# A change to a kernel

A Trainium2 kernel in raw Bass. Each change is traced through the code before it is run; then its result is given, and at the end why.

## The inputs

From the reference program:

~~~python
D_MODEL = 1024
BATCH = 1
SEQ = 512
DEPTH = 2
CHUNK = 64
Q_BLOCK = 128
EPS = 1e-6
NEG = -1e30
FOX_HEADS = 4
FOX_DIM = 64
DIFF_HEADS = 4
DIFF_QK = 64
DIFF_V = 2 * DIFF_QK
MLA_HEADS = 4
MLA_NOPE = 64
MLA_ROPE = 32
MLA_V = 64
MLA_Q_RANK = 256
MLA_KV_RANK = 128
ROPE_THETA = 10000.0
D_FF = 2816
CONV_W = 3
MIX_WIDTH = FOX_HEADS * FOX_DIM + DIFF_HEADS * DIFF_V + MLA_HEADS * MLA_V
IN_SIZES = (FOX_HEADS * FOX_DIM, FOX_HEADS * FOX_DIM, FOX_HEADS * FOX_DIM, FOX_HEADS,
            DIFF_HEADS * 2 * DIFF_QK, DIFF_HEADS * 2 * DIFF_QK, DIFF_HEADS * DIFF_V,
            MLA_Q_RANK, MLA_KV_RANK, MLA_ROPE)
IN_COLS = sum(IN_SIZES)
GRID_W = 64
CTX_LEN = 256
N_MIXERS = 4
F32 = jnp.float32
ML_HEADS = 4
ML_DK = 256
ML_DV = 512
ML_QK = ML_HEADS * ML_DK
ML_INNER = ML_HEADS * ML_DV
ML_CHUNK = 64
ML_SPLITS = (ML_QK, 2 * ML_QK, 2 * ML_QK + ML_INNER, 2 * ML_QK + 2 * ML_INNER, 2 * ML_QK + 3 * ML_INNER)
ML_PROJ = 2 * ML_QK + 3 * ML_INNER + 4 * ML_HEADS
def setup_inputs(seed=0):
    out = dict(first_inputs(seed))
    for name, value in second_inputs(seed + 1).items():
        if name != "x":
            out[name + "_2"] = value
    return out
def setup_inputs(seed=0):
    import zlib
    import numpy as np
    out = dict(_drawn_inputs(seed))
    spreads = {}
    factors = {'diff_norm_g': 3.795,
     'q_norm_g': 8.0,
     'kv_norm_g': 8.0,
     'ln2_g': 2.869,
     'conv_b': 2.844,
     'final_g': 2.731,
     'ada_b_2': 4.021,
     'norm_g_2': 8.0,
     'ml_head_g_2': 8.0,
     'at_q_g_2': 8.0,
     'at_k_g_2': 8.0,
     'at_sink_2': 8.0}
    for name, (base, spread) in spreads.items():
        noise = np.random.default_rng([zlib.crc32(name.encode()), seed]).standard_normal(out[name].shape)
        drawn = base * np.exp(spread * noise) if base else spread * noise
        out[name] = __import__('jax').numpy.asarray(drawn.astype(out[name].dtype))
    for name, factor in factors.items():
        out[name] = (out[name] * factor).astype(out[name].dtype)
    return out
~~~

## The kernel

This version passes the check below. Parts that the changes do not touch are left out, as marked.

~~~python
from contextlib import ExitStack
import math
import numpy as np
import concourse.bass as bass
from concourse import mybir
F32 = mybir.dt.float32
F32R = mybir.dt.float32r
ALU = mybir.AluOpType
ACT = mybir.ActivationFunctionType
AX_X = mybir.AxisListType.X
P = 128
D = 1024
KT = D // P
T = 512
TC = 256
TA = T + TC
NT = T // P
NA = TA // P
DEPTH = 2
EPS = 1e-6
NEG = -1e30
D_FF = 2816
FT = D_FF // P
FF_CHUNKS = [8, 8, 6]
SLOTS = 5
SPLIT_SLOTS = 3
SLOT = 1024
FQ, FK, FV, FG = 0, 256, 512, 768
DQ, DK, DV = 772, 1284, 1796
CQ, CKV, KR = 2308, 2564, 2692
ML_H, ML_DK, ML_DV = 4, 256, 512
ML_T = 2 * 1024
ML_O, ML_Z, ML_G = ML_T + 2048, ML_T + 4096, ML_T + 6144
AT_H, AT_KV = 16, 4
ROW0 = {0: 0, 1: 32}
def weight_jobs():
    jobs = []
    def add(key, src, layer, k0, kn, cols):
        jobs.append((key, src, layer, k0, kn, cols))
    for l in range(DEPTH):
# ... lines 41 to 49 left out
            add(("wo", l, j), "w_o", l, 0, KT, [(256 * j, 256)])
        for j in range(FT):
            add(("up", l, j), "w_up", l, 0, KT, [(256 * j, 256)])
            if j < 12:
                add(("ada", l, j), "ada_w_2", l, 0, KT, [(256 * j, 256)])
        for j in range(4):
            for c in range(3):
                add(("dn", l, j, c), "w_down", l, sum(FF_CHUNKS[:c]), FF_CHUNKS[c], [(256 * j, 256)])
# ... lines 58 to 66 left out
            add(("oz", j), "ml_w_in_2", 0, 0, KT, [(ML_O + 128 * j, 128), (ML_Z + 128 * j, 128)])
        for j in range(4):
            add(("mo", f, j), "ml_w_out_2", 0, 8 * f, 8, [(256 * j, 256)])
    for j in range(4):
        add(("aq", j), "at_w_in_2", 0, 0, KT, [(256 * j, 256)])
    for j in range(2):
        add(("akv", j), "at_w_in_2", 0, 0, KT, [(1024 + 256 * j, 256)])
    for j in range(4):
        add(("az", j), "at_w_in_2", 0, 0, KT, [(1536 + 256 * j, 256)])
    for j in range(4):
        add(("ao", j), "at_w_out_2", 0, 0, KT, [(256 * j, 256)])
    return jobs
PLAIN = ("ada", "uq", "ukv")
def weight_units(jobs):
    units, of, split = [], {}, 0
    for n, (key, src, layer, k0, kn, cols) in enumerate(jobs):
        w = sum(c for _, c in cols)
        parts = [kn] if kn * w <= SLOT else [kn // 2, kn - kn // 2]
        of[key], k = [], k0
        for kk in parts:
            of[key].append(len(units))
            units.append((n, k, kk, w, None if key[0] in PLAIN else split))
            split += key[0] not in PLAIN
            k += kk
    return units, of
def param_columns():
    at, n = {}, 0
    for name, width in [("eps", 1), ("ln1", 16), ("ln2", 16), ("fin", 8), ("ng", 16), ("qn", 4), ("kvn", 2),
                        ("dn", 2), ("fb", 2), ("conv", DEPTH * 4 * 2 * FT), ("lam", DEPTH * 256), ("adab", 48),
                        ("c", 16), ("gbi", 1), ("gbf", 1), ("hg", 16), ("qg", 64), ("kg", 64), ("sink", 16),
                        ("idn", 128)]:
        at[name] = n
        n += width
    return at, n
PC, NPRM = param_columns()
AL, CM, MM, COS, SIN, TAB1 = 0, 2048, 2560, 3072, 3584, 4096
QK, VT, CN, KRB, MQ, MK, MV = 4096, 10240, 13312, 14848, 15360, 17408, 19456
BF, CB, CUM, LAMT = 20480, 22016, 24064, 24576
GUH, GUL, YB = 0, 11264, 22528
HCH, HCL, XC, HN, MQK, MVT, EF = 0, 2048, 4096, 6144, 12288, 15360, 18444
MMX, EMC, ACOL = 23820, 24588, 24804
NC = 22528
GH, SG = 12288, 18444
ATT, ATQ, KTK, ATK, AQT, ATV, AZ = 4096, 5504, 9600, 12672, 15744, 19840, 21376
AKR, ATMP, APT, AO = 15744, 0, 5504, 7424
TAB3 = 640 + 512 + 256
ARENA = 25680
def e_segments(d, s):
    if d == 0:
        off = sum(TA - P * j for j in range(s))
        return [(P * s, TA, off)]
    if s == 0:
        return [(0, P, 0), (TC, TA, P)]
    if s == 1:
        return [(0, TA, 640)]
    off = 640 + 768 + sum(P * (j - 1) for j in range(2, s))
    return [(TC, TC + P * (s - 1), off)]
def e_block(d, s, t):
    for a, b, off in e_segments(d, s):
        if a <= P * t < b:
            return 2688 * d + off + P * t - a
def e_sources(d, t):
    if d == 0:
        return list(range(t + 1))
    if t < 2:
        return list(range(t, 2))
    return [0, 1] + list(range(t, NA))
def units1():
    return ([("fox", h, 0) for h in range(4)] + [("diff", h, c) for h in range(4) for c in range(2)]
            + [("mla", h, 0) for h in range(4)])
def program(nc, wts, prm, tab1, tab3, xt, ct, out, known):
    counts, names = {}, {}
    def tick(engine, *keys):
        counts[engine] = counts.get(engine, 0) + 1
        for k in keys:
            assert (engine, k) not in names, (engine, k)
            names[(engine, k)] = counts[engine]
        return 1
    def at(engine, *key):
        if known is None:
            return 1
        return known[(engine, key)]
    def now(engine):
        return counts[engine]
    jobs = weight_jobs()
    units_w, units_of = weight_units(jobs)
    split_no = {u: v[4] for u, v in enumerate(units_w) if v[4] is not None}
    unit_of_split = {v: u for u, v in split_no.items()}
    with ExitStack() as ctx:
        base = -(-nc.sbuf_base // 64) * 64
        total = SLOTS * SLOT + 2 * SPLIT_SLOTS * SLOT + 3 * KT * T + 4 * T + NPRM + 3 + 496 + ARENA
        ctx.enter_context(nc.sbuf_tensor("slab", [P, total + 16], F32))
        top = [0]
        def place(name, cols, dtype=F32, off=None):
            if off is None:
                off = top[0]
                top[0] += -(-cols // 8) * 8
                assert top[0] <= total + 16, (name, top[0], total)
            t = nc.alloc_sbuf_tensor_at(name, [P, cols], dtype, offset=base + 4 * off)
            return t, off
        def grid(t, b):
            return t[:].rearrange("p (a b) -> p a b", b=b)
        wring = grid(place("wring", SLOTS * SLOT)[0], SLOT)
        wh_t, wh_off = place("wh", SPLIT_SLOTS * SLOT, F32R)
        wl_t, _ = place("wl", SPLIT_SLOTS * SLOT, F32R)
        wh, wl = grid(wh_t, SLOT), grid(wl_t, SLOT)
# ... lines 173 to 177 left out
        norm_sq = grid(place("norm_sq", 2 * T)[0], T)
# ... lines 179 to 183 left out
        mod = place("mod", 96)[0]
        msc = place("msc", 32)[0]
        csil = place("csil", 16)[0]
# ... lines 187 to 194 left out
        ps = ctx.enter_context(nc.psum_tensor("ps", [P, 8, 512], F32))
        psf = ps[:].rearrange("p b n -> p (b n)")
        pe_done = ctx.enter_context(nc.semaphore("pe_done"))
        act_done = ctx.enter_context(nc.semaphore("act_done"))
        dve_done = ctx.enter_context(nc.semaphore("dve_done"))
        pool_done = ctx.enter_context(nc.semaphore("pool_done"))
        slot_loaded = [ctx.enter_context(nc.semaphore(f"slot_loaded{i}")) for i in range(SLOTS)]
        prm_loaded = ctx.enter_context(nc.semaphore("prm_loaded"))
        x_loaded = ctx.enter_context(nc.semaphore("x_loaded"))
        tab1_loaded = ctx.enter_context(nc.semaphore("tab1_loaded"))
        ctx_loaded = ctx.enter_context(nc.semaphore("ctx_loaded"))
        tab3_loaded = ctx.enter_context(nc.semaphore("tab3_loaded"))
        rope_swapped = ctx.enter_context(nc.semaphore("rope_swapped"))
        out_stored = ctx.enter_context(nc.semaphore("out_stored"))
        def cut(off, *shape):
            n = 1
            for s in shape:
                n *= s
            v = arena[:, off:off + n]
            if len(shape) == 2:
                v = v.rearrange("p (a b) -> p a b", b=shape[1])
            if len(shape) == 3:
                v = v.rearrange("p (a b c) -> p a b c", b=shape[1], c=shape[2])
            return v
        def col(name, i=0, n=1):
            return prmt[:, PC[name] + i:PC[name] + i + n]
        idn = col("idn", 0, P)
        conv = prmt[:, PC["conv"]:PC["conv"] + DEPTH * 8 * FT].rearrange("p (l j m) -> p l j m", l=DEPTH, j=4)
        modv = mod[:].rearrange("p (l m j) -> p l m j", l=DEPTH, j=2)
# ... lines 224 to 237 left out
        aks = st[:, 192:216]
# ... lines 239 to 254 left out
        mqk = cut(MQK, 4, TA)
        mvt = cut(MVT, NA, 514)
        hb = norm_sq
        def scratch(tag):
            if tag[0] == "mC":
                return cut(NC, 2, TC), cut(NC + 2 * TC, TC), cut(NC + 3 * TC, TC)
            return norm_sq, norm_acc, rstd
# ... lines 262 to 270 left out
        atk = cut(ATK, 4, TA)
        aqt = cut(AQT, KT, T)
        atv = cut(ATV, NA, 256)
        az = cut(AZ, KT, T)
        apt = cut(APT, 3, 640)
        akr = cut(AKR, NA, 256)
        ao = cut(AO, 2, D)
        atmp = cut(ATMP, 2, D)
        block = ctx.enter_context(nc.Block())
        norms = {}
        for l in range(DEPTH):
            norms[("ln1", l)] = (xL, KT, T, D)
# ... lines 283 to 291 left out
        before = {t: (order[i - 1] if i else None) for i, t in enumerate(order)}
# ... lines 293 to 295 left out
        def split_norm(tag):
            return tag[0] in ("ln1", "ln2", "mC", "mL")
        def last_scaled(tag):
            return ("hl" if split_norm(tag) else "h", tag, tiles_of[tag] - 1)
        @block.sync
        def _(sp):
            for u, (n, k0, kn, w, split) in enumerate(units_w):
                if u >= SLOTS:
                    if u - SLOTS in split_no:
                        sp.wait_ge(pool_done, at("pool", "lo", u - SLOTS))
                    else:
                        sp.wait_ge(pe_done, at("pe", "used", u - SLOTS))
                if u == 0:
                    sp.dma_start(xL.rearrange("p k t -> p (k t)"), xt).then_inc(x_loaded, 16)
                sp.dma_start(wring[:, u % SLOTS, :kn * w], wts[u, :, :kn * w]).then_inc(slot_loaded[u % SLOTS], 16)
                if u == 3:
                    sp.dma_start(arena[:, 0:TAB1], tab1).then_inc(tab1_loaded, 16)
            sp.wait_ge(out_stored, 16 * KT)
        @block.tensor
        def _(pe):
            sems = {"act": act_done, "dve": dve_done, "pool": pool_done}
            readers = {}
            def claim(banks, *reader):
                for b in banks:
                    if b in readers and readers[b] != reader:
                        pe.wait_ge(sems[readers[b][0]], at(*readers[b]))
                    readers[b] = reader
            def plain(key):
                for u in units_of[key]:
                    n, k0, kn, w, _ = units_w[u]
                    pe.wait_ge(slot_loaded[u % SLOTS], 16 * (u // SLOTS + 1))
                    yield u, k0, wring[:, u % SLOTS, :kn * w].rearrange("p (k w) -> p k w", k=kn)
            def project(key, outs, ready=None, start=True, stop=True, claims=None, between=None):
                us = []
                for u in units_of[key]:
                    n, k0, kn, w, sn = units_w[u]
                    v = [r[:, sn % SPLIT_SLOTS, :kn * w].rearrange("p (k w) -> p k w", k=kn) for r in (wh, wl)]
                    us.append((u, k0, kn, v))
                first, last = us[0][1], us[-1][1] + us[-1][2] - 1
                if len(outs) <= 2:
                    steps = [(o, x) for x in us for o in outs]
                else:
                    steps = [(o, x) for o in outs for x in us]
                if ready:
                    steps = [(o, (u, k0 + i, 1, [r[:, i:i + 1, :] for r in v]))
                             for u, k0, kn, v in us for i in range(kn) for o in outs]
                seen = set()
                for n, (o, (u, k0, kn, v)) in enumerate(steps):
                    if u not in seen:
                        pe.wait_ge(pool_done, at("pool", "lo", u))
                        seen.add(u)
                    if claims and k0 == first:
                        claims(n // len(us))
                    if ready and o is outs[0]:
                        ready(k0)
                    names_ = []
                    if not any(x[1][0] == u for x in steps[n + 1:]):
                        names_.append(("used", u))
                    if k0 + kn - 1 == last:
                        names_ += o[2]
                    for i in range(kn):
                        k = k0 + i
                        for j, (a, b) in enumerate(o[1](k, v[0][:, i, :], v[1][:, i, :])):
                            mm = nc.tensor.matmul(o[0], a, b, start=start and k == first and j == 0,
                                                  stop=stop and k == last and j == 2)
                        if between and i < kn - 1:
                            next(between, None)
                    if names_:
                        mm.then_inc(pe_done, tick("pe", *names_))
            def rows(cols, act_h, act_l):
                return lambda k, h, l: ((h[:, cols], act_h(k)), (h[:, cols], act_l(k)), (l[:, cols], act_h(k)))
            def toks(act_h, act_l):
                return lambda k, h, l: ((act_h(k), h), (act_h(k), l), (act_l(k), h))
            def lat(cols):
                return rows(cols, lambda k: hH[:, k, :], lambda k: hLo[:, k, :])
            def lat_toks(t):
                c = slice(128 * t, 128 * t + 128)
                return toks(lambda k: hH[:, k, c], lambda k: hLo[:, k, c])
            def ctx_toks(t):
                c = slice(128 * t, 128 * t + 128)
                return toks(lambda k: hcH[:, k, c], lambda k: hcL[:, k, c])
            def side(i):
                return slice(128 * i, 128 * i + 128)
            def chain(dst, pairs, *keys, start=True, stop=True):
                for i, (a, b) in enumerate(pairs):
                    last = nc.tensor.matmul(dst, a, b, start=start and i == 0, stop=stop and i == len(pairs) - 1)
                last.then_inc(pe_done, tick("pe", *keys))
            def norm(tag):
                nt, w = norms[tag][1:3]
                if nt > 1:
                    pe.wait_ge(pool_done, at("pool", "acc", tag, nt - 1))
                else:
                    pe.wait_ge(act_done, at("act", "sq", tag, 0))
                claim([7], "act", "ln", tag)
                chain(ps[:, 7, :w], [(ones[:], scratch(tag)[1][:, :w])], ("norm", tag))
            pe.wait_ge(pool_done, at("pool", "ones"))
            pe.wait_ge(prm_loaded, 16)
            def modulation(layer, j):
                w = list(plain(("ada", layer, j)))
                for i in range(2):
                    m = 2 * j + i
                    for k in range(KT):
                        u, k0, wv = w[k // 4]
                        last = nc.tensor.matmul(ps[:, 6, 2 * m:2 * m + 2], wv[:, k - k0, side(i)],
                                                csil[:, 2 * k:2 * k + 2], start=k == 0, stop=k == KT - 1)
                        if k < KT - 1 or i == 0:
                            yield
                last.then_inc(pe_done, tick("pe", *[("used", x[0]) for x in w], ("ada", layer, j)))
            pe.wait_ge(act_done, at("act", "csil"))
            units = units1()
            for l in range(DEPTH):
                norm(("ln1", l))
                def h_ready(k):
                    pe.wait_ge(dve_done, at("dve", "hl", ("ln1", l), k))
                for m in range(2):
                    claim([m], "dve", "cn", l, m)
# ... lines 412 to 508 left out
                def h2_ready(k):
                    pe.wait_ge(dve_done, at("dve", "hl", ("ln2", l), k))
# ... lines 511 to 537 left out
            def both(pair, rows_, cols, *names_):
                return [(ps[0:rows_, 2 * pair, 256:512],
                         rows(cols, lambda k: hcH[:, k, :], lambda k: hcL[:, k, :]), []),
                        (ps[0:rows_, 2 * pair + 1, :], lat(cols), list(names_))]
            def hm_ready(k):
                pe.wait_ge(dve_done, at("dve", "hl", ("mL", 0), k))
            claim([0, 1], "dve", "glf")
            project(("gate",), both(0, 100, slice(0, 100), ("gate",)), hm_ready)
            def project_qk(h):
                for j in range(2):
                    for i in range(2):
                        claim([2 * i, 2 * i + 1], "act", "mqk", h, 2 * j + i)
                    project(("mqk", h, j), both(0, P, side(0), ("mqk", h, 2 * j))
                            + both(1, P, side(1), ("mqk", h, 2 * j + 1)))
# ... lines 552 to 562 left out
            def project_v(key, outs, h, j):
                for t in range(NA):
                    if t < 4:
                        claim([t], "act", "mv2", h, j, t)
                project(key, outs, claims=lambda t: claim([t % 4], "act", "mv2", h, j, t) if t >= 4 else None)
# ... lines 568 to 642 left out
            norm(("mC", 1))
            def ha_ready(k):
                pe.wait_ge(dve_done, at("dve", "hl", ("mL", 1), k))
            for j in range(4):
                for t in range(NT):
                    claim([t], "act", "aq", j, t)
                project(("aq", j), [(ps[:, t, 0:256], lat_toks(t), [("aq", j, t)]) for t in range(NT)],
                        ha_ready if j == 0 else None)
            for m in range(KT):
                pe.wait_ge(dve_done, at("dve", "hl", ("mC", 1), m))
            for j in range(2):
                for t in range(NA):
                    claim([t], "act", "akv", j, t)
                project(("akv", j), [(ps[:, t, 0:256], ctx_toks(t) if t < 2 else lat_toks(t - 2), [("akv", j, t)])
                                     for t in range(NA)])
            for j in range(4):
                for i in range(2):
                    claim([(2 * j + i) % 4], "act", "az", 2 * j + i)
                project(("az", j), [(ps[:, (2 * j + i) % 4, :], lat(side(i)), [("az", 2 * j + i)])
                                    for i in range(2)])
            for t in range(NA):
                pe.wait_ge(dve_done, at("dve", "kr2", t))
                claim([4 + t % 2], "act", "kt", t)
                for g in range(4):
                    last = nc.tensor.transpose(ps[:, 4 + t % 2, 128 * g:128 * g + 128],
                                               ktk[:, t, 128 * g:128 * g + 128], idn)
                last.then_inc(pe_done, tick("pe", ("kt", t)))
            for t in range(NT):
                pe.wait_ge(dve_done, at("dve", "qr2", t))
                for half in range(2):
                    claim([6 + half], "act", "qt", t, half)
                    for j in range(4):
                        last = nc.tensor.transpose(ps[:, 6 + half, 128 * j:128 * j + 128],
                                                   atq[:, t, 512 * half + 128 * j:512 * half + 128 * j + 128], idn)
                    last.then_inc(pe_done, tick("pe", ("qt", t, half)))
            nu = AT_H * NT
            pe.wait_ge(act_done, at("act", "kt", NA - 1))
            pe.wait_ge(act_done, at("act", "qt", NT - 1, 1))
            for s in range(nu + 3 + 6):
# ... lines 682 to 729 left out
        def _(act):
            def split(key, part=slice(None)):
                for u in units_of[key][part]:
                    n, k0, kn, w, sn = units_w[u]
                    act.wait_ge(slot_loaded[u % SLOTS], 16 * (u // SLOTS + 1))
                    if sn >= SPLIT_SLOTS:
                        act.wait_ge(pe_done, at("pe", "used", unit_of_split[sn - SPLIT_SLOTS]))
                    nc.scalar.activation(wh[:, sn % SPLIT_SLOTS, :kn * w], wring[:, u % SLOTS, :kn * w],
                                         ACT.Copy).then_inc(act_done, tick("act", ("hi", u)))
            def square(tag, m, key=None):
                src, nt, w, _ = norms[tag]
                if key:
                    act.wait_ge(dve_done, at("dve", *key, m))
                prev = before[tag]
                if m == 0 and prev:
                    act.wait_ge(pe_done, at("pe", "norm", prev))
                if m in (1, 2) and prev:
                    act.wait_ge(dve_done, at("dve", *last_scaled(prev)))
                if m >= 3:
                    act.wait_ge(pool_done, at("pool", "acc", tag, m - 2))
                sq, acc, _ = scratch(tag)
                dst = acc[:, :w] if m == 0 else sq[:, m % 2, :w]
                nc.scalar.activation(dst, src[:, m, :], ACT.Square).then_inc(act_done, tick("act", ("sq", tag, m)))
            def high(tag, dst, j=0):
                _, nt, w, _ = norms[tag]
                sq = scratch(tag)[0]
                for m in range(nt):
                    act.wait_ge(dve_done, at("dve", "ht", tag, m))
                    if tag[0] in ("mC", "mL"):
                        nc.scalar.activation(dst[:, m, :], sq[:, m % 2, :w], ACT.Identity,
                                             bias=modv[:, tag[1], m, j:j + 1]).then_inc(
                            act_done, tick("act", ("hh", tag, m)))
                    else:
                        nc.scalar.activation(dst[:, m, :], sq[:, m % 2, :w], ACT.Copy).then_inc(
                            act_done, tick("act", ("hh", tag, m)))
# ... lines 765 to 796 left out
                def evacuate_qk(m):
                    act.wait_ge(pe_done, at("pe", "qk", l, m))
                    nc.scalar.activation(qk[:, m, :], ps[:, m % 4, :], ACT.Copy).then_inc(
                        act_done, tick("act", ("qk", l, m)))
# ... lines 801 to 981 left out
            for h in range(ML_H):
# ... lines 983 to 1022 left out
                for j in range(8 * f, 8 * f + 9):
# ... lines 1024 to 1034 left out
                    if j > 8 * f:
                        act.wait_ge(dve_done, at("dve", "gated", j - 1))
                        nc.scalar.activation(g_h[:, j - 1 - 8 * f, :], hn[:, j - 1 - 8 * f, :], ACT.Copy).then_inc(
                            act_done, tick("act", ("gh", j - 1)))
                for j in range(4):
                    split(("mo", f, j + 1) if j < 3 else (("mqk", h + 1, 0) if f == 0 else ("aq", 0)))
                    if f:
                        for m in (2 * j, 2 * j + 1):
                            square(("mC", 1), m, ("xmc", 1))
# ... lines 1044 to 1047 left out
            high(("mC", 1), hcH, 1)
            act.wait_ge(dve_done, at("dve", *last_scaled(("mC", 1))))
            act.dma_start(cut(ATT, TAB3), tab3).then_inc(tab3_loaded, 16)
            for j in range(4):
                split(("aq", j + 1) if j < 3 else ("akv", 0))
                for t in range(NT):
                    act.wait_ge(pe_done, at("pe", "aq", j, t))
                    nc.scalar.activation(atq[:, t, 256 * j:256 * j + 256], ps[:, t, 0:256], ACT.Copy).then_inc(
                        act_done, tick("act", ("aq", j, t)))
            for j in range(2):
                split(("akv", 1) if j == 0 else ("az", 0))
                for t in range(NA):
                    act.wait_ge(pe_done, at("pe", "akv", j, t))
                    dst = akr if j == 0 else atv
                    nc.scalar.activation(dst[:, t, :], ps[:, t, 0:256], ACT.Copy).then_inc(
                        act_done, tick("act", ("akv", j, t)))
            split(("az", 1))
            def evacuate_az(m):
                act.wait_ge(pe_done, at("pe", "az", m))
                nc.scalar.activation(az[:, m, :], ps[:, m % 4, :], ACT.Silu).then_inc(act_done, tick("act", ("az", m)))
            for m in range(4):
                evacuate_az(m)
                if m % 2:
                    split(("az", (m + 3) // 2))
            act.wait_ge(dve_done, at("dve", "kss"))
            nc.scalar.activation(aks, aks, ACT.Ln, bias=col("eps"), scale=1.0 / 64).then_inc(act_done, tick("act"))
            act.wait_ge(act_done, now("act"))
            nc.scalar.activation(aks, aks, ACT.Exp, scale=-0.5).then_inc(act_done, tick("act", ("krs",)))
            for m in range(4, KT):
                evacuate_az(m)
            split(("ao", 0))
            for t in range(NT):
                act.wait_ge(dve_done, at("dve", "qss", t))
                nc.scalar.activation(aqs, aqs, ACT.Ln, bias=col("eps"), scale=1.0 / 64).then_inc(act_done, tick("act"))
                act.wait_ge(act_done, now("act"))
                nc.scalar.activation(aqs, aqs, ACT.Exp, scale=-0.5).then_inc(act_done, tick("act", ("qrs", t)))
            for t in range(NA):
                act.wait_ge(pe_done, at("pe", "kt", t))
                nc.scalar.activation(atk[:, :, 128 * t:128 * t + 128],
                                     ps[:, 4 + t % 2, :].rearrange("p (a b) -> p a b", a=4), ACT.Copy).then_inc(
                    act_done, tick("act", ("kt", t)))
            for t in range(NT):
                for half in range(2):
                    act.wait_ge(pe_done, at("pe", "qt", t, half))
                    nc.scalar.activation(aqt[:, 4 * half:4 * half + 4, 128 * t:128 * t + 128],
                                         ps[:, 6 + half, :].rearrange("p (a b) -> p a b", a=4), ACT.Copy).then_inc(
                        act_done, tick("act", ("qt", t, half)))
            nu = AT_H * NT
# ... lines 1096 to 1131 left out
        def _(dve):
            V = nc.vector
# ... lines 1134 to 1155 left out
            def scaled(tag, gain, dst, x=None):
                src, nt, w, _ = norms[tag]
                dve.wait_ge(act_done, at("act", "rstd", tag))
                for m in range(nt):
                    xs = cn[:, 2, :] if tag[0] == "ckv" else src[:, m, :]
                    ds = cn[:, 2, :] if tag[0] == "ckv" else dst[:, m, :]
                    V.scalar_tensor_tensor(out=ds, in0=xs, scalar=gain(m), in1=rstd[:, :w], op0=ALU.mult,
                                           op1=ALU.mult).then_inc(dve_done, tick("dve", ("h", tag, m)))
            dve.wait_ge(prm_loaded, 16)
            V.tensor_scalar(nsk, col("sink", 0, 16), -1.0, None, ALU.mult).then_inc(dve_done, tick("dve", ("nsk",)))
            def modulation(layer):
                dve.wait_ge(pe_done, at("pe", "ada", layer, 11))
                V.tensor_tensor(modv[:, layer], ps[:, 6, 0:48].rearrange("p (m j) -> p m j", j=2),
                                col("adab", 24 * layer, 24).unsqueeze(2).to_broadcast([P, 24, 2]), ALU.add).then_inc(
                    dve_done, tick("dve", ("mod", layer)))
                dve.wait_ge(dve_done, now("dve"))
                for j in range(2):
                    V.scalar_tensor_tensor(out=mscv[:, layer, j], in0=modv[:, layer, 8:16, j], scalar=1.0,
                                           in1=col("ng", 8 * layer, 8), op0=ALU.add, op1=ALU.mult).then_inc(
                        dve_done, tick("dve", ("msc", layer, j)))
            units = units1()
# ... lines 1177 to 1447 left out
            def head_norm(x, r, gain, heads):
                V.tensor_tensor(x, x, r.unsqueeze(2).to_broadcast([P, heads, 64]), ALU.mult).then_inc(
                    dve_done, tick("dve"))
                dve.wait_ge(dve_done, now("dve"))
                V.tensor_tensor(x, x, gain.unsqueeze(1).to_broadcast([P, heads, 64]), ALU.mult).then_inc(
                    dve_done, tick("dve"))
                dve.wait_ge(dve_done, now("dve"))
# ... lines 1455 to 1464 left out
            for t in range(NT):
                if t:
                    dve.wait_ge(dve_done, at("dve", "qr2", t - 1))
                sq = atmp[:, 0, :]
                V.tensor_tensor(sq, atq[:, t, :], atq[:, t, :], ALU.mult).then_inc(dve_done, tick("dve"))
                dve.wait_ge(dve_done, now("dve"))
                V.reduce_sum(aqs, sq.rearrange("p (h d) -> p h d", h=16), AX_X).then_inc(
# ... lines 1472 to 1537 left out
        def _(pool):
            G = nc.gpsimd
            def split(key):
                for u in units_of[key]:
                    n, k0, kn, w, sn = units_w[u]
                    pool.wait_ge(act_done, at("act", "hi", u))
                    pool.wait_ge(pool_done, now("pool"))
                    G.tensor_tensor(wl[:, sn % SPLIT_SLOTS, :kn * w], wring[:, u % SLOTS, :kn * w],
                                    wh[:, sn % SPLIT_SLOTS, :kn * w].bitcast(F32), ALU.subtract).then_inc(
                        pool_done, tick("pool", ("lo", u)))
            def accumulate(tag, *tiles):
                _, nt, w, _ = norms[tag]
                sq, acc, _ = scratch(tag)
                for m in tiles or range(1, nt):
                    if m == 0:
                        continue
                    pool.wait_ge(act_done, at("act", "sq", tag, m))
                    if counts.get("pool"):
                        pool.wait_ge(pool_done, now("pool"))
                    G.tensor_tensor(acc[:, :w], acc[:, :w], sq[:, m % 2, :w], ALU.add).then_inc(
                        pool_done, tick("pool", ("acc", tag, m)))
# ... lines 1559 to 1646 left out
            def rows_norm(h):
                for t in range(NA):
                    pool.wait_ge(act_done, at("act", "mrs", h, t))
                    pool.wait_ge(pool_done, now("pool"))
                    G.tensor_scalar(hb[:, t % 2, :], hb[:, t % 2, :], mss[:, t % 2:t % 2 + 1], None, ALU.mult
                                    ).then_inc(pool_done, tick("pool", ("hn", h, t)))
            for h in range(ML_H):
# ... lines 1654 to 1672 left out
                for j in range(8 * f, 8 * f + 8):
                    split(("oz", j + 1) if j < 8 * f + 7 else ("mo", f, 0))
                for j in range(4):
                    split(("mo", f, j + 1) if j < 3 else (("mqk", h + 1, 0) if f == 0 else ("aq", 0)))
                    if f:
                        for m in (2 * j, 2 * j + 1):
                            accumulate(("mC", 1), m)
                            accumulate(("mL", 1), m)
            for j in range(1, 4):
                split(("aq", j))
            for j in range(2):
                split(("akv", j))
            for j in range(4):
                split(("az", j))
            split(("ao", 0))
            for i in range(NT):
                for half in range(2):
# ... lines 1690 to 1725 left out
    jobs = weight_jobs()
    units, _ = weight_units(jobs)
    wts = np.zeros((len(units), P, SLOT), np.float32)
    for u, (n, k0, kn, width, _) in enumerate(units):
        key, src, layer, _, _, cols = jobs[n]
# ... lines 1731 to 1738 left out
    def put(name, i, value):
        prm[:value.shape[0], PC[name] + i:PC[name] + i + value.shape[1]] = value
    def columns(v):
        return v.reshape(-1, P).T
    def rows(v):
        return np.broadcast_to(v.reshape(1, -1), (P, v.size))
# ... lines 1745 to 1774 left out
def build(nc, shapes, known):
    t = {n: nc.dram_tensor(n, s, F32, kind="ExternalInput").ap() for n, s in shapes.items()}
    out = nc.dram_tensor("out_t", (P, KT, T), F32, kind="ExternalOutput").ap()
    return program(nc, t["wts"], t["prm"], t["tab1"], t["tab3"], t["xt"], t["ct"], out, known)
# ... lines 1779 to 1782 left out
    wts, prm, xt, ct = layout(a)
# ... lines 1784 to 1793 left out
~~~

## The check

Each version is built for the chip and then run in the instruction-level simulator with its race detector on. The run must end, and the outputs must be finite and agree with the reference within bounds. A version can fail by a data race, a semaphore race, a deadlock, NaN or inf, wrong values, a read of memory that it has not written, or a refusal by the build. The simulator fills memory that was never written with NaN and refuses most reads of bytes that still belong to an earlier tile.

## Change 1, to the kernel above

~~~diff
--- before.py
+++ after.py
@@ -24,6 +24,7 @@
 FF_CHUNKS = [8, 8, 6]
 SLOTS = 5
 SPLIT_SLOTS = 3
+ADA_SLOTS = 2
 SLOT = 1024
 FQ, FK, FV, FG = 0, 256, 512, 768
 DQ, DK, DV = 772, 1284, 1796
@@ -50,8 +51,8 @@
             add(("wo", l, j), "w_o", l, 0, KT, [(256 * j, 256)])
         for j in range(FT):
             add(("up", l, j), "w_up", l, 0, KT, [(256 * j, 256)])
-            if j < 12:
-                add(("ada", l, j), "ada_w_2", l, 0, KT, [(256 * j, 256)])
+            if 1 <= j <= 12:
+                add(("ada", l, j - 1), "ada_w_2", l, 0, KT, [(256 * j - 256, 256)])
         for j in range(4):
             for c in range(3):
                 add(("dn", l, j, c), "w_down", l, sum(FF_CHUNKS[:c]), FF_CHUNKS[c], [(256 * j, 256)])
@@ -67,11 +68,12 @@
             add(("oz", j), "ml_w_in_2", 0, 0, KT, [(ML_O + 128 * j, 128), (ML_Z + 128 * j, 128)])
         for j in range(4):
             add(("mo", f, j), "ml_w_out_2", 0, 8 * f, 8, [(256 * j, 256)])
-    for j in range(4):
-        add(("aq", j), "at_w_in_2", 0, 0, KT, [(256 * j, 256)])
+    add(("az", 0), "at_w_in_2", 0, 0, KT, [(1536, 256)])
     for j in range(2):
         add(("akv", j), "at_w_in_2", 0, 0, KT, [(1024 + 256 * j, 256)])
     for j in range(4):
+        add(("aq", j), "at_w_in_2", 0, 0, KT, [(256 * j, 256)])
+    for j in range(1, 4):
         add(("az", j), "at_w_in_2", 0, 0, KT, [(1536 + 256 * j, 256)])
     for j in range(4):
         add(("ao", j), "at_w_out_2", 0, 0, KT, [(256 * j, 256)])
@@ -102,7 +104,7 @@
 AL, CM, MM, COS, SIN, TAB1 = 0, 2048, 2560, 3072, 3584, 4096
 QK, VT, CN, KRB, MQ, MK, MV = 4096, 10240, 13312, 14848, 15360, 17408, 19456
 BF, CB, CUM, LAMT = 20480, 22016, 24064, 24576
-GUH, GUL, YB = 0, 11264, 22528
+GUH, GUL, YB, ADAW = 0, 11264, 22528, 24064
 HCH, HCL, XC, HN, MQK, MVT, EF = 0, 2048, 4096, 6144, 12288, 15360, 18444
 MMX, EMC, ACOL = 23820, 24588, 24804
 NC = 22528
@@ -152,6 +154,9 @@
     units_w, units_of = weight_units(jobs)
     split_no = {u: v[4] for u, v in enumerate(units_w) if v[4] is not None}
     unit_of_split = {v: u for u, v in split_no.items()}
+    ada_units = [u for u, v in enumerate(units_w) if jobs[v[0]][0][0] == "ada"]
+    main_units = [u for u in range(len(units_w)) if u not in ada_units]
+    turn = {u: i for us in (ada_units, main_units) for i, u in enumerate(us)}
     with ExitStack() as ctx:
         base = -(-nc.sbuf_base // 64) * 64
         total = SLOTS * SLOT + 2 * SPLIT_SLOTS * SLOT + 3 * KT * T + 4 * T + NPRM + 3 + 496 + ARENA
@@ -198,6 +203,7 @@
         act_done = ctx.enter_context(nc.semaphore("act_done"))
         dve_done = ctx.enter_context(nc.semaphore("dve_done"))
         pool_done = ctx.enter_context(nc.semaphore("pool_done"))
+        ada_loaded = [ctx.enter_context(nc.semaphore(f"ada_loaded{i}")) for i in range(ADA_SLOTS)]
         slot_loaded = [ctx.enter_context(nc.semaphore(f"slot_loaded{i}")) for i in range(SLOTS)]
         prm_loaded = ctx.enter_context(nc.semaphore("prm_loaded"))
         x_loaded = ctx.enter_context(nc.semaphore("x_loaded"))
@@ -276,6 +282,13 @@
         akr = cut(AKR, NA, 256)
         ao = cut(AO, 2, D)
         atmp = cut(ATMP, 2, D)
+        ada_ring = [cut(ADAW, SLOT), norm_sq.rearrange("p a b -> p (a b)")]
+        def raw(u):
+            return ada_ring[turn[u] % ADA_SLOTS] if u in ada_units else wring[:, turn[u] % SLOTS, :]
+        def loaded(u):
+            return ada_loaded[turn[u] % ADA_SLOTS] if u in ada_units else slot_loaded[turn[u] % SLOTS]
+        def loads(u):
+            return 16 * (turn[u] // (ADA_SLOTS if u in ada_units else SLOTS) + 1)
         block = ctx.enter_context(nc.Block())
         norms = {}
         for l in range(DEPTH):
@@ -300,14 +313,21 @@
         @block.sync
         def _(sp):
             for u, (n, k0, kn, w, split) in enumerate(units_w):
-                if u >= SLOTS:
-                    if u - SLOTS in split_no:
-                        sp.wait_ge(pool_done, at("pool", "lo", u - SLOTS))
+                i = turn[u]
+                if u in ada_units:
+                    if i >= ADA_SLOTS:
+                        sp.wait_ge(pe_done, at("pe", "used", ada_units[i - ADA_SLOTS]))
+                    if i % 24 < ADA_SLOTS:
+                        sp.wait_ge(dve_done, at("dve", "hl", ("ln2", i // 24), KT - 1))
+                elif i >= SLOTS:
+                    last = main_units[i - SLOTS]
+                    if last in split_no:
+                        sp.wait_ge(pool_done, at("pool", "lo", last))
                     else:
-                        sp.wait_ge(pe_done, at("pe", "used", u - SLOTS))
+                        sp.wait_ge(pe_done, at("pe", "used", last))
                 if u == 0:
                     sp.dma_start(xL.rearrange("p k t -> p (k t)"), xt).then_inc(x_loaded, 16)
-                sp.dma_start(wring[:, u % SLOTS, :kn * w], wts[u, :, :kn * w]).then_inc(slot_loaded[u % SLOTS], 16)
+                sp.dma_start(raw(u)[:, :kn * w], wts[u, :, :kn * w]).then_inc(loaded(u), 16)
                 if u == 3:
                     sp.dma_start(arena[:, 0:TAB1], tab1).then_inc(tab1_loaded, 16)
             sp.wait_ge(out_stored, 16 * KT)
@@ -323,8 +343,8 @@
             def plain(key):
                 for u in units_of[key]:
                     n, k0, kn, w, _ = units_w[u]
-                    pe.wait_ge(slot_loaded[u % SLOTS], 16 * (u // SLOTS + 1))
-                    yield u, k0, wring[:, u % SLOTS, :kn * w].rearrange("p (k w) -> p k w", k=kn)
+                    pe.wait_ge(loaded(u), loads(u))
+                    yield u, k0, raw(u)[:, :kn * w].rearrange("p (k w) -> p k w", k=kn)
             def project(key, outs, ready=None, start=True, stop=True, claims=None, between=None):
                 us = []
                 for u in units_of[key]:
@@ -355,11 +375,11 @@
                         names_ += o[2]
                     for i in range(kn):
                         k = k0 + i
+                        if between:
+                            next(between, None)
                         for j, (a, b) in enumerate(o[1](k, v[0][:, i, :], v[1][:, i, :])):
                             mm = nc.tensor.matmul(o[0], a, b, start=start and k == first and j == 0,
                                                   stop=stop and k == last and j == 2)
-                        if between and i < kn - 1:
-                            next(between, None)
                     if names_:
                         mm.then_inc(pe_done, tick("pe", *names_))
             def rows(cols, act_h, act_l):
@@ -391,16 +411,16 @@
             pe.wait_ge(pool_done, at("pool", "ones"))
             pe.wait_ge(prm_loaded, 16)
             def modulation(layer, j):
-                w = list(plain(("ada", layer, j)))
-                for i in range(2):
-                    m = 2 * j + i
-                    for k in range(KT):
-                        u, k0, wv = w[k // 4]
-                        last = nc.tensor.matmul(ps[:, 6, 2 * m:2 * m + 2], wv[:, k - k0, side(i)],
-                                                csil[:, 2 * k:2 * k + 2], start=k == 0, stop=k == KT - 1)
-                        if k < KT - 1 or i == 0:
-                            yield
-                last.then_inc(pe_done, tick("pe", *[("used", x[0]) for x in w], ("ada", layer, j)))
+                for u, k0, wv in plain(("ada", layer, j)):
+                    for i in range(2):
+                        m = 24 * (k0 // 4) + 2 * j + i
+                        for k in range(k0, k0 + 4):
+                            last = nc.tensor.matmul(ps[:, 6, 2 * m:2 * m + 2], wv[:, k - k0, side(i)],
+                                                    csil[:, 2 * k:2 * k + 2], start=k == k0, stop=k == k0 + 3)
+                            if (i, k) != (1, k0 + 3):
+                                yield
+                    last.then_inc(pe_done, tick("pe", ("used", u), *([("ada", layer, j)] if k0 else [])))
+                    yield
             pe.wait_ge(act_done, at("act", "csil"))
             units = units1()
             for l in range(DEPTH):
@@ -643,23 +663,24 @@
             norm(("mC", 1))
             def ha_ready(k):
                 pe.wait_ge(dve_done, at("dve", "hl", ("mL", 1), k))
+            def project_az(j):
+                for i in range(2):
+                    claim([(2 * j + i) % 4], "act", "az", 2 * j + i)
+                project(("az", j), [(ps[:, (2 * j + i) % 4, :], lat(side(i)), [("az", 2 * j + i)])
+                                    for i in range(2)], ha_ready if j == 0 else None)
+            project_az(0)
+            for m in range(KT):
+                pe.wait_ge(dve_done, at("dve", "hl", ("mC", 1), m))
+            for j in range(2):
+                for t in range(4):
+                    claim([t], "act", "akv", j, t)
+                project(("akv", j), [(ps[:, t % 4, 0:256], ctx_toks(t) if t < 2 else lat_toks(t - 2),
+                                      [("akv", j, t)]) for t in range(NA)],
+                        claims=lambda t: claim([t % 4], "act", "akv", j, t) if t >= 4 else None)
             for j in range(4):
                 for t in range(NT):
                     claim([t], "act", "aq", j, t)
-                project(("aq", j), [(ps[:, t, 0:256], lat_toks(t), [("aq", j, t)]) for t in range(NT)],
-                        ha_ready if j == 0 else None)
-            for m in range(KT):
-                pe.wait_ge(dve_done, at("dve", "hl", ("mC", 1), m))
-            for j in range(2):
-                for t in range(NA):
-                    claim([t], "act", "akv", j, t)
-                project(("akv", j), [(ps[:, t, 0:256], ctx_toks(t) if t < 2 else lat_toks(t - 2), [("akv", j, t)])
-                                     for t in range(NA)])
-            for j in range(4):
-                for i in range(2):
-                    claim([(2 * j + i) % 4], "act", "az", 2 * j + i)
-                project(("az", j), [(ps[:, (2 * j + i) % 4, :], lat(side(i)), [("az", 2 * j + i)])
-                                    for i in range(2)])
+                project(("aq", j), [(ps[:, t, 0:256], lat_toks(t), [("aq", j, t)]) for t in range(NT)])
             for t in range(NA):
                 pe.wait_ge(dve_done, at("dve", "kr2", t))
                 claim([4 + t % 2], "act", "kt", t)
@@ -667,6 +688,8 @@
                     last = nc.tensor.transpose(ps[:, 4 + t % 2, 128 * g:128 * g + 128],
                                                ktk[:, t, 128 * g:128 * g + 128], idn)
                 last.then_inc(pe_done, tick("pe", ("kt", t)))
+            for j in range(1, 4):
+                project_az(j)
             for t in range(NT):
                 pe.wait_ge(dve_done, at("dve", "qr2", t))
                 for half in range(2):
@@ -731,10 +754,10 @@
             def split(key, part=slice(None)):
                 for u in units_of[key][part]:
                     n, k0, kn, w, sn = units_w[u]
-                    act.wait_ge(slot_loaded[u % SLOTS], 16 * (u // SLOTS + 1))
+                    act.wait_ge(loaded(u), loads(u))
                     if sn >= SPLIT_SLOTS:
                         act.wait_ge(pe_done, at("pe", "used", unit_of_split[sn - SPLIT_SLOTS]))
-                    nc.scalar.activation(wh[:, sn % SPLIT_SLOTS, :kn * w], wring[:, u % SLOTS, :kn * w],
+                    nc.scalar.activation(wh[:, sn % SPLIT_SLOTS, :kn * w], raw(u)[:, :kn * w],
                                          ACT.Copy).then_inc(act_done, tick("act", ("hi", u)))
             def square(tag, m, key=None):
                 src, nt, w, _ = norms[tag]
@@ -1037,7 +1060,7 @@
                         nc.scalar.activation(g_h[:, j - 1 - 8 * f, :], hn[:, j - 1 - 8 * f, :], ACT.Copy).then_inc(
                             act_done, tick("act", ("gh", j - 1)))
                 for j in range(4):
-                    split(("mo", f, j + 1) if j < 3 else (("mqk", h + 1, 0) if f == 0 else ("aq", 0)))
+                    split(("mo", f, j + 1) if j < 3 else (("mqk", h + 1, 0) if f == 0 else ("az", 0)))
                     if f:
                         for m in (2 * j, 2 * j + 1):
                             square(("mC", 1), m, ("xmc", 1))
@@ -1048,44 +1071,48 @@
             high(("mC", 1), hcH, 1)
             act.wait_ge(dve_done, at("dve", *last_scaled(("mC", 1))))
             act.dma_start(cut(ATT, TAB3), tab3).then_inc(tab3_loaded, 16)
+            def evacuate_az(m):
+                act.wait_ge(pe_done, at("pe", "az", m))
+                nc.scalar.activation(az[:, m, :], ps[:, m % 4, :], ACT.Silu).then_inc(act_done, tick("act", ("az", m)))
+            split(("akv", 0))
+            evacuate_az(0)
+            evacuate_az(1)
+            for j in range(2):
+                nxt = ("akv", 1) if j == 0 else ("aq", 0)
+                split(nxt, slice(0, 1))
+                for t in range(NA):
+                    if t == 4:
+                        split(nxt, slice(1, 2))
+                    act.wait_ge(pe_done, at("pe", "akv", j, t))
+                    dst = akr if j == 0 else atv
+                    nc.scalar.activation(dst[:, t, :], ps[:, t % 4, 0:256], ACT.Copy).then_inc(
+                        act_done, tick("act", ("akv", j, t)))
             for j in range(4):
-                split(("aq", j + 1) if j < 3 else ("akv", 0))
+                split(("aq", j + 1) if j < 3 else ("az", 1))
                 for t in range(NT):
                     act.wait_ge(pe_done, at("pe", "aq", j, t))
                     nc.scalar.activation(atq[:, t, 256 * j:256 * j + 256], ps[:, t, 0:256], ACT.Copy).then_inc(
                         act_done, tick("act", ("aq", j, t)))
-            for j in range(2):
-                split(("akv", 1) if j == 0 else ("az", 0))
-                for t in range(NA):
-                    act.wait_ge(pe_done, at("pe", "akv", j, t))
-                    dst = akr if j == 0 else atv
-                    nc.scalar.activation(dst[:, t, :], ps[:, t, 0:256], ACT.Copy).then_inc(
-                        act_done, tick("act", ("akv", j, t)))
-            split(("az", 1))
-            def evacuate_az(m):
-                act.wait_ge(pe_done, at("pe", "az", m))
-                nc.scalar.activation(az[:, m, :], ps[:, m % 4, :], ACT.Silu).then_inc(act_done, tick("act", ("az", m)))
-            for m in range(4):
-                evacuate_az(m)
-                if m % 2:
-                    split(("az", (m + 3) // 2))
-            act.wait_ge(dve_done, at("dve", "kss"))
-            nc.scalar.activation(aks, aks, ACT.Ln, bias=col("eps"), scale=1.0 / 64).then_inc(act_done, tick("act"))
-            act.wait_ge(act_done, now("act"))
-            nc.scalar.activation(aks, aks, ACT.Exp, scale=-0.5).then_inc(act_done, tick("act", ("krs",)))
-            for m in range(4, KT):
-                evacuate_az(m)
-            split(("ao", 0))
+                if j == 0:
+                    act.wait_ge(dve_done, at("dve", "kss"))
+                    nc.scalar.activation(aks, aks, ACT.Ln, bias=col("eps"), scale=1.0 / 64).then_inc(
+                        act_done, tick("act"))
+                    act.wait_ge(act_done, now("act"))
+                    nc.scalar.activation(aks, aks, ACT.Exp, scale=-0.5).then_inc(act_done, tick("act", ("krs",)))
+            for t in range(NA):
+                act.wait_ge(pe_done, at("pe", "kt", t))
+                nc.scalar.activation(atk[:, :, 128 * t:128 * t + 128],
+                                     ps[:, 4 + t % 2, :].rearrange("p (a b) -> p a b", a=4), ACT.Copy).then_inc(
+                    act_done, tick("act", ("kt", t)))
             for t in range(NT):
                 act.wait_ge(dve_done, at("dve", "qss", t))
                 nc.scalar.activation(aqs, aqs, ACT.Ln, bias=col("eps"), scale=1.0 / 64).then_inc(act_done, tick("act"))
                 act.wait_ge(act_done, now("act"))
                 nc.scalar.activation(aqs, aqs, ACT.Exp, scale=-0.5).then_inc(act_done, tick("act", ("qrs", t)))
-            for t in range(NA):
-                act.wait_ge(pe_done, at("pe", "kt", t))
-                nc.scalar.activation(atk[:, :, 128 * t:128 * t + 128],
-                                     ps[:, 4 + t % 2, :].rearrange("p (a b) -> p a b", a=4), ACT.Copy).then_inc(
-                    act_done, tick("act", ("kt", t)))
+                if t < 3:
+                    split(("az", t + 2) if t < 2 else ("ao", 0))
+                    evacuate_az(2 * t + 2)
+                    evacuate_az(2 * t + 3)
             for t in range(NT):
                 for half in range(2):
                     act.wait_ge(pe_done, at("pe", "qt", t, half))
@@ -1167,7 +1194,10 @@
                 dve.wait_ge(pe_done, at("pe", "ada", layer, 11))
                 V.tensor_tensor(modv[:, layer], ps[:, 6, 0:48].rearrange("p (m j) -> p m j", j=2),
                                 col("adab", 24 * layer, 24).unsqueeze(2).to_broadcast([P, 24, 2]), ALU.add).then_inc(
-                    dve_done, tick("dve", ("mod", layer)))
+                    dve_done, tick("dve"))
+                dve.wait_ge(dve_done, now("dve"))
+                V.tensor_tensor(modv[:, layer], ps[:, 6, 48:96].rearrange("p (m j) -> p m j", j=2),
+                                modv[:, layer], ALU.add).then_inc(dve_done, tick("dve", ("mod", layer)))
                 dve.wait_ge(dve_done, now("dve"))
                 for j in range(2):
                     V.scalar_tensor_tensor(out=mscv[:, layer, j], in0=modv[:, layer, 8:16, j], scalar=1.0,
@@ -1465,6 +1495,7 @@
             for t in range(NT):
                 if t:
                     dve.wait_ge(dve_done, at("dve", "qr2", t - 1))
+                dve.wait_ge(act_done, at("act", "aq", 3, t))
                 sq = atmp[:, 0, :]
                 V.tensor_tensor(sq, atq[:, t, :], atq[:, t, :], ALU.mult).then_inc(dve_done, tick("dve"))
                 dve.wait_ge(dve_done, now("dve"))
@@ -1542,7 +1573,7 @@
                     n, k0, kn, w, sn = units_w[u]
                     pool.wait_ge(act_done, at("act", "hi", u))
                     pool.wait_ge(pool_done, now("pool"))
-                    G.tensor_tensor(wl[:, sn % SPLIT_SLOTS, :kn * w], wring[:, u % SLOTS, :kn * w],
+                    G.tensor_tensor(wl[:, sn % SPLIT_SLOTS, :kn * w], raw(u)[:, :kn * w],
                                     wh[:, sn % SPLIT_SLOTS, :kn * w].bitcast(F32), ALU.subtract).then_inc(
                         pool_done, tick("pool", ("lo", u)))
             def accumulate(tag, *tiles):
@@ -1673,16 +1704,16 @@
                 for j in range(8 * f, 8 * f + 8):
                     split(("oz", j + 1) if j < 8 * f + 7 else ("mo", f, 0))
                 for j in range(4):
-                    split(("mo", f, j + 1) if j < 3 else (("mqk", h + 1, 0) if f == 0 else ("aq", 0)))
+                    split(("mo", f, j + 1) if j < 3 else (("mqk", h + 1, 0) if f == 0 else ("az", 0)))
                     if f:
                         for m in (2 * j, 2 * j + 1):
                             accumulate(("mC", 1), m)
                             accumulate(("mL", 1), m)
-            for j in range(1, 4):
-                split(("aq", j))
             for j in range(2):
                 split(("akv", j))
             for j in range(4):
+                split(("aq", j))
+            for j in range(1, 4):
                 split(("az", j))
             split(("ao", 0))
             for i in range(NT):
~~~

### Trace

1. The hunks in order.
- `ADA_SLOTS = 2`. In `weight_jobs`, `("ada", l, j-1)` follows `("up", l, j)` for j = 1..12. The tail becomes az 0, akv, aq, az 1–3, ao.
- `ADAW = 24064`. `ada_units`, `main_units` and `turn` are new, as are the `ada_loaded` semaphores.
- `ada_ring` is arena 24064..25088 plus `norm_sq`. `raw`, `loaded` and `loads` replace direct ring indexing.
- SP gets separate reuse waits. `plain` uses the helpers. `between` runs before each k.
- PE `modulation` makes one group per half of K, in bank 6 columns 0..96. DVE adds the two halves.
- The attention projections are reordered on PE, ACT and Pool. DVE gains a wait on `("act","aq",3,t)`.

2. Are the ring sizes and counts right? An ada job has kn*w = 8*256 = 2048, so it makes two units of 4*256 = 1024. That is 24 units a layer, matching `i % 24` and `i // 24`. `norm_sq` is 2*512 = 1024 columns, exactly SLOT. The other slot ends at 25088, below ARENA 25680. For i = 0, 1, 2, 47 the slots are 0, 1, 0, 1 and `loads` gives 16, 16, 32, 384. Main units use their own `turn`, so `slot_loaded` counts stay dense. Both operands remain F32 in SBUF, legal for the DMA and the matmul.

3. Can the ada DMA overwrite live `norm_sq` data? The first two units of a layer wait on `("hl", ("ln2", l), KT-1)`. That is DVE's last use of the ln2 tiles, and it follows ACT's `hh`. Later units wait on `used` two turns back. In the other direction, the next `square` writes `norm_sq`. With its `key` it waits for a DVE update of x, which follows the down projections on PE. The Trainium skill says matmuls complete in program order, so a down projection's increment follows the ada reads if those are issued among the up projections. The call site of `modulation` is left out, so that last condition rests on an unseen line; the job order fits it.

4. What else lies at 24064..25088? CUM and LAMT belong to the mixer phase, which precedes the ln2 `hl`. YB starts at 22528 and its cut is left out; 24064 leaves it three 512-column tiles. EMC 24588 and ACOL 24804 belong to the second block, after layer 1. The writers of LAMT are left out. Nothing printed writes it early.

5. Can SP's in-order queue deadlock now? Take the harshest case, where PE consumes ada 0 during up 0. SP must first issue up 1. Numbering up0a as 0, up1b is 3 and waits on main unit -2, whose `lo` comes before up 0's. Ada 0 waits for ln2 `hl` 7. PE may be stopped at k = 0, but DVE and ACT finish `high` without PE; splits are limited to three slots, so ACT could not have passed up1b earlier in any case. For a middle trip, ada j needs up j+1 issued, and its second unit (2j+3) waits on unit 2j-2, which is up (j-1)a. PE has already needed that one. Ada ja waits on `used` of ada (j-1)a, earlier on PE. No cycle.

6. Does `modulation` finish under the new `between`? Each unit issues 8 matmuls, with 7 yields inside and one after the increment, so 16 `next` calls finish a job. An up projection with two outs has four steps of kn = 4, giving 16 calls; in `ready` mode it has 16 steps of one. The sixteenth call issues matmul 16 and its increment. `k0` is 0 then 4, so `("ada", layer, j)` is ticked once. `mm` is reassigned after `next`, and the generator's tick precedes it in both issue and count.

7. Are the bank 6 groups sound? m = 24*(k0//4)+2j+i reaches 47, columns 94..95. Each group's four matmuls are contiguous in that bank, closed before the next `start`. The skill's warning is about two open groups clearing each other's bits; none is open here. DVE reads columns 0..48 plus `adab`, waits, then reads 48..96 with one PSUM input and SBUF `modv`. The name `("mod", layer)` sits on the second op, so a claim on it covers both PSUM reads.

8. Attention order: do splits match units? ACT splits az0, akv0, akv1, aq0..3, az1, az2, az3, ao0. Pool's list is identical, as is the job order. Number az0a as 0. akv0b (3) waits `used` 0, freed by PE after k = 3 of az 0 with no evacuation in between.

9. Can the four-bank akv projection deadlock? PE claims banks 0..3; t = 4 waits for the evacuation of t = 0, t = 5 for t = 1. ACT splits akv1a (4, waits unit 1), evacuates t = 0..3, then splits akv1b (5, waits unit 2, akv0a). That unit is released in the t = 5 step, which needs only evacuations 0 and 1, both done. For j = 1, aq0a waits on akv0b, finished by then, and aq0b on akv1a at t = 5, likewise. The callback index is `n // len(us)` = t, called at `k0 == first`. The evacuation reads `t % 4`, agreeing with PE.

10. The aq stage: aq1b waits on aq0a, released in aq 0's t = 3 step, whose four banks were claimed beforehand. The `kss` wait comes after aq 0 is evacuated. Kt transposes then wait on `kr2`, which gets `krs` from ACT; ACT evacuates kt before its qss loop. At t = 0 ACT splits az2, whose second unit waits on az1a; PE reaches az 1 after kt 5 and needs aq 3 evacuations, complete. At t = 2 ao0b waits on az3a, which needs banks 2,3 freed by az 2,3, evacuated at t = 0. DVE's q loop waits on ACT's `("act", "aq", 3, t)` and `qrs`, neither of which needs qt, so PE doing az before qt closes no cycle.

11. Do earlier writes hit live arena data? az tiles 0 and 1 occupy 21376..22400, below the mC scratch at 22528; ACT has also waited on `last_scaled(("mC",1))`. Tile 2 starts at 22400 and comes much later. Old SG or gate data there was consumed before az 0, since PE's mo matmuls precede it. akr (15744..17280) is read before qt writes aqt. atmp overlaps hcH at 0..2048: the k-side wait is left out, but akv 0, akv 1 and their keys keep their relative order. DVE's first atq read used to be covered by akv following aq; the new wait on `("act","aq",3,t)` replaces that, and earlier column blocks precede it on ACT.

12. Weighing: no printed line gives a fault. The riskiest access is the ada DMA into `norm_sq`, closed by the wait on `("hl", ("ln2", i // 24), KT - 1)` on entry and by PE order before the down projections on exit. The residual risk is in unseen lines: the call site of `modulation`, LAMT's writer and the k-side wait for atmp. If one failed, a race would be met first. The forecast is a pass.

Verdict before the run: it passes the check (chance of passing: 77 in 100).

### Result

The version passed the check.

## Why change 1 passed

A near version failed with a data race:

~~~text
RaceCondition: Single-core race (core 0)
WRITE(arena_65) without proper synchronization with prior op READ(arena_65) which is PE instruction #1384, but this WRITE is only synchronized with PE instructions through #1383. The current op is SDMA packets on HWDGE queue of SP (qSPDynamicHW) engines 0,1,2,3,4,5,6,7,8,9,10,11,12,13,14,15 (#42 on engine 0).
Prior Instruction I-2647 :  PE Matmult out=[dt.float32@ps_set+3074:[[4096, 128], [1, 2]]] in=[dt.float32@csil_64_set+6:[[16, 128], [1, 2]], dt.float32@arena_65_set+24960:[[25680, 128], [1, 128]]] start_tensor_calc=False stop_tensor_calc=True tile_size=(128, 128) tile_position=(0, 0)  update:S[pe_done]++1
[cut]
~~~

From that version to this one:

~~~diff
--- before.py
+++ after.py
@@ -376,9 +376,9 @@
                     for i in range(kn):
                         k = k0 + i
+                        if between:
+                            next(between, None)
                         for j, (a, b) in enumerate(o[1](k, v[0][:, i, :], v[1][:, i, :])):
                             mm = nc.tensor.matmul(o[0], a, b, start=start and k == first and j == 0,
                                                   stop=stop and k == last and j == 2)
-                        if between:
-                            next(between, None)
                     if names_:
                         mm.then_inc(pe_done, tick("pe", *names_))
@@ -1496,4 +1496,5 @@
                 if t:
                     dve.wait_ge(dve_done, at("dve", "qr2", t - 1))
+                dve.wait_ge(act_done, at("act", "aq", 3, t))
                 sq = atmp[:, 0, :]
                 V.tensor_tensor(sq, atq[:, t, :], atq[:, t, :], ALU.mult).then_inc(dve_done, tick("dve"))
~~~

The fault in the message turns on one rule, from the code: `tick` numbers `pe_done` increments in the order of the calls, so the carrying matmuls must be issued in that order too. The Trainium skill adds that PE matmuls complete in program order.

The weakest spot is `next(between, None)` inside `project`. An ada unit's eighth matmul carries an increment, and `modulation` issues and ticks it within that call. `mm.then_inc(pe_done, tick("pe", *names_))` runs later. Here `next` precedes the step's matmuls, so the ada increment comes first in issue and in count.

In the near version `next` followed them. The eighth call, at the end of the second four-k step, then issued the ada matmul after `mm` yet ticked it first. Value N was named `("used", u)` for the ada unit, but `mm`'s completion already supplied it.

The message fits: bank 6 offset 3074 is m = 1, csil+6 is k = 3, and 24960 = 24064 + 3·256 + 128. That is the last matmul of ada 0's first unit, PE #1384, carrying an increment. The write is covered only through #1383, likely `mm`. It is likely the reload of arena slot 0 by SP, waiting on `at("pe", "used", ada_units[i - ADA_SLOTS])`.

The trace in hindsight. The forecast was right. Step 6 decided it: "the generator's tick precedes it in both issue and count", which is exactly what the near version broke, though step 12 ranked the `norm_sq` DMA as riskiest. The second hunk, the DVE wait on `at("act", "aq", 3, t)`, orders DVE after ACT and has no part in this message; step 11 gives its reason. Recounted: 16 `next` calls per ada job, `loads` of 384 at i = 47, m up to 47, and ao0b waiting on az3a. Steps 3, 4, 7, 11 and 12 lean partly on left-out lines: the call site of `modulation`, the bank 6 claim, LAMT's writer and the k-side wait for atmp. The pass settles those for the simulator; a run on the chip was not run.

To carry over. When interleaved work from a generator ticks the same counting semaphore as its host loop, check that each increment's matmul is issued in the order of the tick calls, especially when the call moves across a matmul whose increment is attached later.
